# A change to a kernel

A Trainium2 kernel in raw Bass. Each change is traced through the code before it is run; then its result is given, and at the end why.

## The inputs

From the reference program:

~~~python
D_MODEL = 1024
BATCH = 1
SEQ = 2048
DEPTH = 1
PLE_DIM = 256
HG_HEADS = 8
HG_KEY = 128
HG_VAL = 128
HG_KWIDTH = HG_HEADS * HG_KEY
HG_WIDTH = HG_HEADS * HG_VAL
HG_CHUNK = 64
S5_GROUP = 16
S5_WIDTH = 512
S5_GROUPS = S5_WIDTH // S5_GROUP
S5_STATE = 64
DT_MIN = 0.001
DT_MAX = 0.1
NORM_EPS = 1e-6
IN_SIZES = (HG_KWIDTH, HG_KWIDTH, HG_WIDTH, HG_WIDTH, S5_WIDTH, S5_WIDTH, D_MODEL, D_MODEL)
IN_COLS = HG_KWIDTH * 2 + HG_WIDTH * 2 + S5_WIDTH * 2 + D_MODEL * 2
kernel_name = "hybrid_hgrn2_s5_gated_block"
_drawn_inputs = setup_inputs
def setup_inputs(seed: int = 0) -> dict:
    key = jax.random.key(seed)
    ks = jax.random.split(key, 24)
    n = lambda k, shape, scale: jax.random.normal(k, shape, jnp.float32) * scale
    L, G, N, C = DEPTH, S5_GROUPS, S5_STATE, S5_GROUP
    a_im_base = jnp.pi * jnp.arange(N, dtype=jnp.float32)
    return {
        "x": n(ks[0], (BATCH, SEQ, D_MODEL), 1.0),
        "p": n(ks[1], (DEPTH, BATCH, SEQ, PLE_DIM), 1.0),
        "norm_g": 1.0 + n(ks[2], (L, D_MODEL), 0.02),
        "w_in": n(ks[3], (L, D_MODEL, IN_COLS), D_MODEL ** -0.5),
        "hg_lb": n(ks[4], (DEPTH + 1, HG_KWIDTH), 0.1),
        "hg_norm_g": 1.0 + n(ks[5], (L, HG_WIDTH), 0.02),
        "w_o_hg": n(ks[6], (L, HG_WIDTH, D_MODEL), HG_WIDTH ** -0.5),
        "s5_a_re": -0.5 + n(ks[7], (L, G, N), 0.01),
        "s5_a_im": a_im_base[None, None, :] + n(ks[8], (L, G, N), 0.01),
        "s5_log_dt": jax.random.uniform(ks[9], (L, G), jnp.float32, math.log(DT_MIN), math.log(DT_MAX)),
        "s5_b_re": n(ks[10], (L, G, N, C), (2.0 * C) ** -0.5),
        "s5_b_im": n(ks[11], (L, G, N, C), (2.0 * C) ** -0.5),
        "s5_c_re": n(ks[12], (L, G, C, N), N ** -0.5),
        "s5_c_im": n(ks[13], (L, G, C, N), N ** -0.5),
        "s5_d": n(ks[14], (L, G, C), 1.0),
        "w_glu": n(ks[15], (L, S5_WIDTH, 2 * S5_WIDTH), S5_WIDTH ** -0.5),
        "b_glu": n(ks[16], (L, 2 * S5_WIDTH), 0.01),
        "w_o_s5": n(ks[17], (L, S5_WIDTH, D_MODEL), S5_WIDTH ** -0.5),
        "w_out": n(ks[18], (L, D_MODEL, D_MODEL), D_MODEL ** -0.5),
        "ple_norm_g": 1.0 + n(ks[19], (L, D_MODEL), 0.02),
        "w_ple": n(ks[20], (L, PLE_DIM, D_MODEL), PLE_DIM ** -0.5),
        "w_ple_gate": n(ks[21], (L, D_MODEL, D_MODEL), D_MODEL ** -0.5),
        "final_norm_g": 1.0 + n(ks[22], (D_MODEL,), 0.02),
    }
def setup_inputs(seed=0):
    import zlib
    import numpy as np
    out = dict(_drawn_inputs(seed))
    spreads = {}
    factors = {'norm_g': 4.389,
     'hg_norm_g': 60.724,
     's5_a_re': 64.0,
     's5_a_im': 52.616,
     's5_log_dt': 53.472,
     's5_b_re': 64.0,
     's5_b_im': 64.0,
     's5_c_re': 64.0,
     's5_c_im': 64.0,
     'b_glu': 168.24,
     'ple_norm_g': 200.0,
     'final_norm_g': 22.472,
     'p': 3.542,
     'w_ple': 3.544,
     'w_ple_gate': 5.042}
    for name, (base, spread) in spreads.items():
        noise = np.random.default_rng([zlib.crc32(name.encode()), seed]).standard_normal(out[name].shape)
        drawn = base * np.exp(spread * noise) if base else spread * noise
        out[name] = __import__('jax').numpy.asarray(drawn.astype(out[name].dtype))
    for name, factor in factors.items():
        out[name] = (out[name] * factor).astype(out[name].dtype)
    return out
~~~

## The kernel

This version passes the check below. Parts that the changes do not touch are left out, as marked.

~~~python
from contextlib import ExitStack
import concourse.bass as bass
from concourse import mybir
F32 = mybir.dt.float32
F32R = mybir.dt.float32r
U32 = mybir.dt.uint32
ALU = mybir.AluOpType
ACT = mybir.ActivationFunctionType
ds = bass.ds
P = 128
SEQ = 2048
D = 1024
KT = D // P
TT = 512
NT = SEQ // TT
HEADS = 8
CH = 64
NCH = TT // CH
NPAIR = TT // P
# ... lines 20 to 25 left out
GC = 16
NS = 64
SC = 8
NCK = SEQ // SC
# ... lines 30 to 43 left out
    def sb(self, name, shape, dt=F32):
        return self.stack.enter_context(self.nc.sbuf_tensor(f"{self.tag}_{name}", shape, dt))
    def ps(self, name, shape=(P, TT)):
        return self.stack.enter_context(self.nc.psum_tensor(f"{self.tag}_{name}", list(shape), F32))
    def sem(self, name):
        s = self.stack.enter_context(self.nc.semaphore(f"{self.tag}_{name}"))
        self.nums.append(s.num)
        return s
# ... lines 52 to 68 left out
    for half, src in enumerate(blocks):
# ... lines 70 to 74 left out
    for half in range(2):
        sp.wait_ge(c["prefetched"][half], 16 * number + 16)
        sp.sem_inc(raw_in[half], 16)
def phase_norm_in(nc, c, a, u_hi, u_lo):
    FIRST = 4
    with Bufs(nc, "n0") as m:
# ... lines 81 to 83 left out
        u = m.sb("u", [P, 4, TT])
        lb2 = m.sb("lb2", [P, 2, HEADS])
        lbm = m.sb("lbm", [P, HEADS])
        lbs = m.sb("lbs", [P, HEADS])
        ms = m.ps("ms", (P, NT, TT))
        first_in, x_in = [m.sem(f"first_in{i}") for i in range(FIRST)], [m.sem(f"x_in{i}") for i in range(1, NT)]
        small_in = m.sem("small_in")
        sq_done, ms_done, ln_done, rstd_done = (m.sem(n) for n in ("sq", "ms", "ln", "rstd"))
        u_done, hi_done, lo_done = (m.sem(n) for n in ("u", "hi", "lo"))
        ones_done, lb_done, lbe_done = m.sem("ones"), m.sem("lb"), m.sem("lbe")
        mk = m.sem("masks")
        block = m.block()
        @block.sync
        def _(sp):
            for i in range(FIRST):
                ks = slice(i * KT // FIRST, (i + 1) * KT // FIRST)
                sp.dma_start(xs[:, 0, ks], a["x"][:, ks, 0:TT]).then_inc(first_in[i], 16)
            for dst, src in ((c["norm_g"][:], a["norm_g"]), (c["ple_g"][:], a["ple_norm_g"]),
                             (c["fin_g"][:], a["final_norm_g"]), (c["hg_g"][:], a["hg_norm_g"]),
                             (c["b_glu"][:], a["b_glu"]), (lb2[:], a["hg_lb"])):
                sp.dma_start(dst, src).then_inc(small_in, 16)
            for t in range(1, NT):
                if t >= 3:
                    sp.wait_ge(u_done, KT * (t - 2))
                sp.dma_start(xs[:, t % 3], a["x"][:, :, t * TT:(t + 1) * TT]).then_inc(x_in[t - 1], 16)
            prefetch(sp, c, [a["w_in"][FB], a["w_in"][GB]])
        @block.gpsimd
        def _(pool):
            pool.memset(c["ones"][:], 1.0).then_inc(ones_done, 1)
            pool.memset(c["ident"][:], 0.0).then_inc(mk, 1)
            pool.memset(c["causal"][:], 1.0).then_inc(mk, 1)
            pool.memset(c["restart"][:], 1.0).then_inc(mk, 1)
            pool.wait_ge(mk, 3)
            pool.affine_select(out=c["ident"][:], in_=c["ident"][:], compare_op=ALU.not_equal, fill=1.0,
                               base=0, pattern=[[-1, P]], channel_multiplier=1).then_inc(mk, 1)
# ... lines 119 to 126 stand in the diff
            for n in range(NT * KT):
                t, k = n // KT, n % KT
                pe.wait_ge(sq_done, n + 1)
                pe.matmul(ms[:, t], c["ones"][:], sq[:, n % 2], start=k == 0, stop=k == KT - 1).then_inc(ms_done, 1)
        @block.scalar
        def _(act):
            def square(n):
                t, k = n // KT, n % KT
                if t == 0 and k % (KT // FIRST) == 0:
                    act.wait_ge(first_in[k // (KT // FIRST)], 16)
                elif k == 0:
                    act.wait_ge(x_in[t - 1], 16)
                if n >= 2:
                    act.wait_ge(ms_done, n - 1)
                act.activation(sq[:, n % 2], xs[:, t % 3, k], ACT.Square).then_inc(sq_done, 1)
            def one_over_rms(t):
                act.wait_ge(ms_done, KT * (t + 1))
                if t >= 2:
                    act.wait_ge(u_done, KT * (t - 1))
                act.activation(rstd[:, t % 2], ms[:, t], ACT.Ln, scale=1.0 / D, bias=c["eps"][:]).then_inc(ln_done, 1)
                act.wait_ge(ln_done, t + 1)
                act.activation(rstd[:, t % 2], rstd[:, t % 2], ACT.Exp, scale=-0.5).then_inc(rstd_done, 1)
            for k in range(KT):
                square(k)
            act.preload_act_table_set("natural_log_exp_and_others")
            act.wait_ge(lb_done, 1)
            one_over_rms(0)
            act.wait_ge(lb_done, 3)
            act.activation(lb2[:], lb2[:], ACT.Exp).then_inc(lbe_done, 1)
            for t in range(NT):
                for k in range(KT):
                    n = t * KT + k
                    act.wait_ge(u_done, n + 1)
                    act.activation(u_hi[:, k, t * TT:(t + 1) * TT], u[:, n % 4], ACT.Copy).then_inc(hi_done, 1)
                    if t + 1 < NT and k < KT // 2:
# ... lines 162 to 166 left out
        def _(dve):
            def split_lo(n):
                t, k = n // KT, n % KT
                dve.wait_ge(hi_done, n + 1)
                at = slice(t * TT, (t + 1) * TT)
                dve.tensor_tensor(u_lo[:, k, at], u[:, n % 4], u_hi[:, k, at].bitcast(F32), ALU.subtract).then_inc(lo_done, 1)
            dve.memset(c["eps"][:], EPS).then_inc(lb_done, 1)
            dve.wait_ge(small_in, 16 * 6)
            dve.tensor_tensor(lbm[:], lb2[:, 0], lb2[:, 1], ALU.max).then_inc(lb_done, 1)
            dve.wait_ge(lb_done, 2)
            dve.tensor_tensor(lb2[:], lb2[:], lbm[:].rearrange("p (a h) -> p a h", a=1).to_broadcast([P, 2, HEADS]),
                              ALU.subtract).then_inc(lb_done, 1)
            for t in range(NT):
                dve.wait_ge(rstd_done, t + 1)
                for k in range(KT):
                    n = t * KT + k
                    if n >= 4:
                        dve.wait_ge(lo_done, n - 3)
                    dve.scalar_tensor_tensor(u[:, n % 4], xs[:, t % 3, k], c["norm_g"][:, k:k + 1], rstd[:, t % 2],
                                             ALU.mult, ALU.mult).then_inc(u_done, 1)
                    if n >= 2:
                        split_lo(n - 2)
                if t == 0:
                    dve.wait_ge(lbe_done, 1)
                    dve.tensor_tensor(lbs[:], lb2[:, 0], lb2[:, 1], ALU.add).then_inc(lb_done, 1)
                    dve.wait_ge(lb_done, 4)
                    dve.reciprocal(lbs[:], lbs[:]).then_inc(lb_done, 1)
                    dve.wait_ge(lb_done, 5)
                    dve.tensor_tensor(c["lb"][:], lb2[:, 0], lbs[:], ALU.mult).then_inc(lb_done, 1)
                    dve.wait_ge(lb_done, 6)
                    dve.tensor_scalar(c["omlb"][:], c["lb"][:], -1.0, 1.0, ALU.mult, ALU.add).then_inc(lb_done, 1)
                    dve.tensor_scalar(c["nomlb"][:], c["lb"][:], 1.0, None, ALU.subtract).then_inc(lb_done, 1)
            split_lo(NT * KT - 2)
            split_lo(NT * KT - 1)
def phase_hgrn(nc, c, a, u_hi, u_lo):
    STEPS = HEADS * NT
    KIND = [FB, GB, IB, QB]
    with Bufs(nc, "hg") as m:
        raw = c["raw"]
        w_hi = m.sb("w_hi", [P, 4, KT, P], F32R)
        w_lo = m.sb("w_lo", [P, 4, KT, P], F32R)
# ... lines 208 to 215 stand in the diff
        ivn = m.sb("ivn", [P, NPAIR, P])
        sT = m.sb("sT", [P, NPAIR, P])
        osq = m.sb("osq", [P, TT])
# ... lines 219 to 225 stand in the diff
        pf, pg, pi, pq = (m.ps(n) for n in ("pf", "pg", "pi", "pq"))
        pk, pv, psc, po = (m.ps(n) for n in ("pk", "pv", "psc", "po"))
        raw_in = [m.sem(f"raw_in{i}") for i in range(2)]
        w_hi_done, w_lo_done, proj_done = m.sem("w_hi"), m.sem("w_lo"), m.sem("proj")
        turned, kv_done, o_done, ms_done = (m.sem(n) for n in ("turned", "kv", "o", "ms"))
        sigf, sigg, iv_done, lf_done = (m.sem(n) for n in ("sigf", "sigg", "ivc", "lfd"))
        coef_done, e2_done, e1_done = m.sem("coefd"), m.sem("e2"), m.sem("e1")
        ivn_done, osq_done, ln_done, rstd_done = (m.sem(n) for n in ("ivn", "osqd", "ln", "rstdd"))
# ... lines 234 to 240 stand in the diff
        def heads(engine, head):
            head(0, True, False)
            with engine.Fori(1, HEADS - 1) as h:
                head(h, False, False)
            head(HEADS - 1, False, True)
        @block.sync
        def _(sp):
            def head(h, first, last):
                for kind in range(2 if first else 0, 4):
                    sp.wait_ge(w_lo_done, h * 4 + kind - 1)
                    sp.dma_start(raw[:, kind % 2], a["w_in"][ds(h + KIND[kind], 1)].rearrange("a p k c -> (a p) k c")
                                 ).then_inc(raw_in[kind % 2], 16)
            prefetched(sp, c, 0, raw_in)
            heads(sp, head)
            sp.wait_ge(w_lo_done, HEADS * 4)
            prefetch(sp, c, [a["w_in"][UB], a["w_in"][UB + 1]])
            sp.wait_ge(y_done, STEPS)
            sp.dma_start(a["o_gated"][HEADS - 1, :, (NT - 1) * TT:], y[:]).then_inc(last_out, 16)
            sp.wait_ge(last_out, 16)
        @block.gpsimd
        def _(pool):
            def head(h, first, last):
                for t in range(NT - 1 if last else NT):
                    pool.wait_ge(y_done, h * NT + t + 1)
                    pool.dma_start(a["o_gated"][ds(h, 1), :, t * TT:(t + 1) * TT].rearrange("a p n -> (a p) n"),
                                   y[:]).then_inc(o_out, 16)
            pool.memset(sT[:], 0.0).then_inc(zeroed, 1)
            heads(pool, head)
            pool.wait_ge(o_out, 16 * STEPS - 16)
        @block.tensor
        def _(pe):
            def project(n, t, kind, new_weights):
                if new_weights:
                    pe.wait_ge(w_lo_done, n + kind + 1)
                out = (pf, pg, pi, pq)[kind]
                at = slice(t * TT, (t + 1) * TT)
                for k in range(KT):
                    ins = split_matmuls(pe, out[:], w_hi[:, kind, k], w_lo[:, kind, k], u_hi[:, k, at], u_lo[:, k, at],
# ... lines 279 to 319 stand in the diff
                pe.matmul(psc[:], ones_r[:], osq_lo[:], start=False, stop=True).then_inc(ms_done, 1)
            def head(h, first, last):
                for t in range(NT):
                    n = h * NT + t
                    recur = not (first and t == 0)
                    if recur:
                        pe.wait_ge(sigf, n)
                    project(n, t, 0, t == 0)
                    if recur:
                        turn(n - 1, first and t == 1)
                        pe.wait_ge(sg_done, n)
                    project(n, t, 1, t == 0)
                    if recur:
                        outer(n - 1)
                    project(n, t, 2, t == 0)
                    if recur:
                        attend(n - 1, first and t == 1)
                    project(n, t, 3, t == 0)
                    if recur:
                        mean_square(n - 1)
            heads(pe, head)
            turn(STEPS - 1, False)
            outer(STEPS - 1)
            attend(STEPS - 1, False)
            mean_square(STEPS - 1)
        @block.scalar
        def _(act):
            def round_weights(h, kind):
                act.wait_ge(raw_in[kind % 2], (h * 2 + kind // 2 + 1) * 16)
                act.activation(w_hi[:, kind], raw[:, kind % 2], ACT.Copy).then_inc(w_hi_done, 1)
            def turned_iv(s):
                act.wait_ge(turned, s * 3 * NPAIR + 2 * NPAIR)
                act.activation(ivn[:].rearrange("p a n -> p (a n)"), pv[:], ACT.Copy).then_inc(ivn_done, 1)
            def norm(s, first):
                act.wait_ge(o_done, (s + 1) * NPAIR)
                if not first:
                    act.wait_ge(yn_done, s)
                act.activation(osq[:], po[:], ACT.Square).then_inc(osq_done, 1)
# ... lines 358 to 360 left out
                act.activation(osq[:], psc[:], ACT.Ln, scale=1.0 / P, bias=c["eps"][:]).then_inc(ln_done, 1)
                act.wait_ge(ln_done, s + 1)
                act.activation(osq[:], osq[:], ACT.Exp, scale=-0.5).then_inc(rstd_done, 1)
            def head(h, first, last):
                for t in range(NT):
# ... lines 366 to 369 left out
                    if recur:
                        act.wait_ge(ke_done, n)
                    act.activation(sig[:], pf[:], ACT.Sigmoid).then_inc(sigf, 1)
                    if split:
                        round_weights(h + 1, 0)
                    if recur:
                        turned_iv(n - 1)
                    act.wait_ge(proj_done, n * 4 + 2)
                    if not first or t >= 2:
                        act.wait_ge(y_done, n - 1)
                    act.activation(sg[:, t % 2], pg[:], ACT.Sigmoid).then_inc(sigg, 1)
                    act.preload_act_table_set("natural_log_exp_and_others")
                    act.wait_ge(lfin_done, n + 1)
                    act.activation(lf[:], lf[:], ACT.Ln).then_inc(lf_done, 1)
                    if split:
                        round_weights(h + 1, 1)
                    act.wait_ge(arg_done, n + 1)
                    act.activation(coef[:], coef[:], ACT.Exp).then_inc(coef_done, 1)
                    act.wait_ge(d_done, n + 1)
                    act.activation(b[:], lf[:], ACT.Exp, scale=-1.0).then_inc(e2_done, 1)
                    act.activation(lf[:], lf[:], ACT.Exp).then_inc(e1_done, 1)
                    act.wait_ge(proj_done, n * 4 + 3)
                    act.activation(iv[:], pi[:], ACT.Copy).then_inc(iv_done, 1)
                    if split:
                        round_weights(h + 1, 2)
                    if recur:
                        norm(n - 1, first and t == 1)
                    if split:
                        act.wait_ge(proj_done, n * 4 + 4)
                        round_weights(h + 1, 3)
            act.activation(ones_r[:], c["ones"][:], ACT.Copy).then_inc(ones_done, 1)
            for kind in range(4):
                round_weights(0, kind)
            heads(act, head)
            turned_iv(STEPS - 1)
            norm(STEPS - 1, False)
        @block.vector
        def _(dve):
# ... lines 408 to 413 stand in the diff
                dve.tensor_tensor(w_lo[:, kind], raw[:, kind % 2], w_hi[:, kind].bitcast(F32),
                                  ALU.subtract).then_inc(w_lo_done, 1)
            def turned_scores(s):
                dve.wait_ge(turned, (s + 1) * 3 * NPAIR)
                dve.tensor_copy(ken[:].rearrange("p a n -> p (a n)"), pk[:]).then_inc(ken_done, 1)
# ... lines 419 to 438 stand in the diff
            def gate(s, h, t):
                dve.wait_ge(rstd_done, s + 1)
                if not (isinstance(s, int) and s == 0):
                    dve.wait_ge(o_out, s * 16)
                dve.scalar_tensor_tensor(y[:], po[:], c["hg_g"][:, ds(h, 1)], osq[:], ALU.mult, ALU.mult).then_inc(yn_done, 1)
                dve.wait_ge(yn_done, s + 1)
                dve.tensor_tensor(y[:], y[:], sg[:, t % 2], ALU.mult).then_inc(y_done, 1)
            def head(h, first, last):
                for t in range(NT):
                    n = h * NT + t
                    recur = not (first and t == 0)
                    split = t == NT - 1 and not last
                    if recur:
                        dve.wait_ge(qe_done, n)
                    dve.wait_ge(sigf, n + 1)
                    dve.tensor_scalar(lf[:], sig[:], c["omlb"][:, ds(h, 1)], c["lb"][:, ds(h, 1)], ALU.mult,
                                      ALU.add).then_inc(lfin_done, 1)
                    if split:
                        split_weights(h + 1, 0)
                    if recur:
                        turned_scores(n - 1)
                        carry_state(n - 1, t == 1)
                    dve.wait_ge(sigg, n + 1)
                    dve.tensor_tensor(sg[:, t % 2], pg[:], sg[:, t % 2], ALU.mult).then_inc(sg_done, 1)
                    dve.wait_ge(lf_done, n + 1)
                    dve.tensor_tensor_scan(b[:], c["restart"][:], lf[:], 0.0, ALU.mult, ALU.add).then_inc(scan_done, 1)
                    if split:
                        split_weights(h + 1, 1)
                    dve.wait_ge(scan_done, n + 1)
                    dve.wait_ge(r_done, 2 * n + 1)
                    dve.tensor_tensor(col(R[:, 1:NCH + 1]), ends, mids, ALU.subtract).then_inc(r_done, 1)
                    dve.wait_ge(r_done, 2 * n + 2)
                    dve.tensor_tensor(col(coef[:]), col(R[:, 0:NCH]), mids, ALU.add).then_inc(arg_done, 1)
                    dve.tensor_tensor(chunks(lf), chunks(b), mids.to_broadcast([P, NCH, CH]), ALU.subtract).then_inc(d_done, 1)
# ... lines 473 to 490 stand in the diff
            dve.wait_ge(zeroed, 1)
            heads(dve, head)
            turned_scores(STEPS - 1)
            carry_state(STEPS - 1, False)
            split_square(STEPS - 1)
            gate(STEPS - 1, HEADS - 1, NT - 1)
def phase_s5(nc, c, a, u_hi, u_lo):
    NB, U_BLOCKS, Z_BLOCKS = 24, S5KT, 2 * S5KT
    NL = 2 * SC + 1
    NW = NCK // NT
    with Bufs(nc, "s5") as m:
        raw = c["raw"]
        w_hi = m.sb("w_hi", [P, 2, KT, P], F32R)
        w_lo = m.sb("w_lo", [P, 2, KT, P], F32R)
        stage = m.sb("stage", [P, NT, TT])
        are, aim, dt = m.sb("are", [P, PAIRS]), m.sb("aim", [P, PAIRS]), m.sb("dt", [P, PAIRS])
        bre, bim = m.sb("bre", [P, PAIRS, GC]), m.sb("bim", [P, PAIRS, GC])
        cre, cim = m.sb("cre", [P, PAIRS, GC]), m.sb("cim", [P, PAIRS, GC])
        dd = m.sb("dd", [GC, 2, PAIRS])
        kk = m.sb("kk", [P, NL])
        nn = m.sb("nn", [P, NCK])
        adt, turns = m.sb("adt", [P, PAIRS]), m.sb("turns", [P, PAIRS])
        mag, tn = m.sb("mag", [P, PAIRS, NL]), m.sb("tn", [P, PAIRS, NL])
        lr, li = m.sb("lr", [P, PAIRS, NL]), m.sb("li", [P, PAIRS, NL])
        den, nr = m.sb("den", [P, PAIRS]), m.sb("nr", [P, PAIRS])
        sr, si, st = m.sb("sr", [P, PAIRS]), m.sb("si", [P, PAIRS]), m.sb("st", [P, PAIRS])
        rho = m.sb("rho", [P, PAIRS])
        f_hi, f_lo = m.sb("f_hi", [P, PAIRS]), m.sb("f_lo", [P, PAIRS])
        bb = m.sb("bb", [P, 2, GC])
        X = m.sb("X", [P, 2, SC, GC])
        Z = m.sb("Z", [P, 2, SC + 1, GC])
        mt = m.sb("mt", [P, SC + 1, GC])
        w_in_t = m.sb("w_in_t", [P, 2, P])
        msb = m.sb("msb", [GC, 2, SC, GC])
# ... lines 525 to 532 left out
        py = [m.ps(f"py{q}") for q in range(2)]
# ... lines 534 to 537 left out
        sig_done, staged, stored = m.sem("sig"), m.sem("staged"), m.pool_dma_sem("stored")
# ... lines 539 to 541 left out
        xz_done, turned_done, msb_done, intra_in = m.sem("xz"), m.sem("turned"), m.sem("msb_d"), m.sem("intra_in")
# ... lines 543 to 558 left out
        def _(sp):
            def load_weights(b, r):
                sp.dma_start(raw[:, r], a["w_in"][ds(b + UB, 1)].rearrange("a p k c -> (a p) k c")).then_inc(raw_in[r], 16)
            def load_u(p, r):
                for q in range(2):
                    src = a["us"][ds(p * 2 + q, 1)].rearrange("a c j n -> (a j) c n")
                    sp.dma_start(U[:, r, q], src).then_inc(u_in[r], 16)
            def body(b, p, r, first, last):
# ... lines 567 to 579 left out
                for j in range(SC):
                    rows = slice(j * GC, (j + 1) * GC)
                    sp.dma_start(w_intra[rows, r, :, j * GC:P], msb[:, :, 0:SC - j].rearrange("c q j d -> c q (j d)")
                                 ).then_inc(intra_in, 16)
            prefetched(sp, c, 1, raw_in)
            for dst, src in ((are[:], a["s5_a_re"]), (aim[:], a["s5_a_im"]), (bre[:], a["s5_b_re"]), (bim[:], a["s5_b_im"]),
                             (cre[:], a["s5_c_re"]), (cim[:], a["s5_c_im"]), (dd[:], a["s5_d"]),
                             (dt[0:NS], a["s5_log_dt"][0:1].to_broadcast([NS, PAIRS])),
                             (dt[NS:P], a["s5_log_dt"][1:2].to_broadcast([NS, PAIRS]))):
# ... lines 589 to 597 left out
        def _(pool):
# ... lines 599 to 607 left out
            def store_y(p, r):
                pool.wait_ge(gelu_done, p + 1)
                for q in range(2):
                    dst = a["ys"][ds(p * 2 + q, 1)].rearrange("a c j n -> (a j) c n")
                    pool.dma_start(dst, ysb[:, r, q]).then_inc(ys_out[r], 16)
            def body(b, p, r, first, last):
                if p is not None and not first:
                    store_y(p - 1, 1 - r)
                for t in range(NT):
# ... lines 617 to 620 left out
                    else:
                        out = a["silu_z"][b - U_BLOCKS:b - U_BLOCKS + 1] if p is None else a["gates"][ds(p, 1)]
# ... lines 623 to 630 left out
        def _(pe):
            def project(b, r, t, first, ks=range(KT)):
                if not first and ks[0] == 0:
                    pe.wait_ge(staged, (b - 1) * NT + t + 1)
                at = slice(t * TT, (t + 1) * TT)
                for k in ks:
                    ins = split_matmuls(pe, ps[t][:], w_hi[:, r, k], w_lo[:, r, k], u_hi[:, k, at], u_lo[:, k, at],
                                        k == 0, k == KT - 1)
                if ks[-1] == KT - 1:
                    ins.then_inc(proj_done, 1)
            def body(b, p, r, first, last):
# ... lines 642 to 645 left out
                if p is not None:
# ... lines 647 to 649 left out
                    for q in range(2):
                        pe.transpose(px[:, q * P:(q + 1) * P], X[:, q].rearrange("p j c -> p (j c)"), c["ident"][:])
                    for q in range(2):
                        rows = slice(q * NS, (q + 1) * NS)
                        for k in range(2):
                            ins = pe.matmul(py[q][0:GC, NCK:NCK + P], bb[rows, k],
                                            Z[rows, k, 0:SC].rearrange("p j c -> p (j c)"), start=k == 0, stop=k == 1)
                    ins.then_inc(mats_done, 1)
                project(b, r, 1, head, range(3, KT))
                project(b, r, 2, head, range(0, 2))
                if p is not None:
# ... lines 661 to 664 left out
                    for k in range(2):
                        for q in range(2):
                            ins = pe.matmul(pin[q * NS:(q + 1) * NS, k * NCK:(k + 1) * NCK], w_in_t[:, k, q * NS:(q + 1) * NS],
                                            U[:, r, q], start=True, stop=True)
                    ins.then_inc(pin_done, 1)
                project(b, r, 2, head, range(2, KT))
                project(b, r, 3, head)
                if p is not None:
# ... lines 673 to 676 left out
                    for k in range(2):
                        for q in range(2):
                            rows = slice(q * NS, (q + 1) * NS)
                            ins = pe.matmul(py[q][:, 0:NCK], Z[rows, k, 1:SC + 1].rearrange("p j c -> p (j c)"),
                                            Hp[rows, k], start=False, stop=k == 1)
                    ins.then_inc(y_done, 1)
            slots(pe, body)
        @block.scalar
        def _(act):
            n_par = [0]
            def par(ins):
                n_par[0] += 1
                ins.then_inc(par_act, 1)
# ... lines 690 to 692 left out
            def gelu(p, r):
# ... lines 694 to 696 left out
                for q in range(2):
                    ins = act.activation(ysb[:, r, q], py[q][:, 0:NCK], ACT.Gelu_apprx_tanh)
                ins.then_inc(gelu_done, 1)
# ... lines 700 to 732 left out
        def _(dve):
            def split_weights(b, r):
                dve.wait_ge(w_hi_done, b + 1)
                dve.tensor_tensor(w_lo[:, r], raw[:, r], w_hi[:, r].bitcast(F32), ALU.subtract).then_inc(w_lo_done, 1)
            n_par = [0]
            def par(ins):
                n_par[0] += 1
                ins.then_inc(par_dve, 1)
                dve.wait_ge(par_dve, n_par[0])
            def parameters():
                bk = lambda x: x[:].rearrange("p (a b) -> p a b", b=1).to_broadcast([P, PAIRS, NL])
                bn = kk[:].rearrange("p (a b) -> p a b", a=1).to_broadcast([P, PAIRS, NL])
# ... lines 745 to 751 left out
                par(dve.tensor_scalar(li[:], tn[:], MAGIC, MAGIC, ALU.add, ALU.subtract))
                par(dve.tensor_tensor(tn[:], tn[:], li[:], ALU.subtract))
                par(dve.tensor_scalar(lr[:], tn[:], 0.25, None, ALU.add))
                par(dve.tensor_scalar(li[:], lr[:], MAGIC, MAGIC, ALU.add, ALU.subtract))
                dve.tensor_tensor(lr[:], lr[:], li[:], ALU.subtract).then_inc(chain, 1)
                dve.wait_ge(chain, 1)
                par(dve.tensor_copy(li[:], tn[:]))
                par(dve.tensor_scalar(f_hi[:], at(tn, SC), 192.0, 192.0, ALU.add, ALU.subtract))
                par(dve.tensor_tensor(f_lo[:], at(tn, SC), f_hi[:], ALU.subtract))
# ... lines 761 to 766 left out
                par(dve.tensor_tensor(den[:], den[:], st[:], ALU.add))
                par(dve.reciprocal(den[:], den[:]))
                par(dve.tensor_scalar(nr[:], at(lr, 1), 1.0, None, ALU.subtract))
                par(dve.tensor_tensor(sr[:], nr[:], are[:], ALU.mult))
                par(dve.tensor_tensor(st[:], at(li, 1), aim[:], ALU.mult))
                par(dve.tensor_tensor(sr[:], sr[:], st[:], ALU.add))
# ... lines 773 to 775 left out
                par(dve.tensor_tensor(si[:], si[:], st[:], ALU.subtract))
                par(dve.tensor_tensor(si[:], si[:], den[:], ALU.mult))
            LINKS = 38
            def pair(p, r, first):
                n = [0]
                def link(ins):
                    n[0] += 1
                    ins.then_inc(chain, 1)
                    dve.wait_ge(chain, p * LINKS + (n[0] + 1))
                pc = ds(p, 1)
                power = lambda x, j0, nj: x[:, pc, j0:j0 + nj].rearrange("p a j -> p j a").to_broadcast([P, nj, GC])
                chan = lambda x, nj: x.to_broadcast([P, nj, GC])
                sin, cos = trig[:, 0], trig[:, 1]
                def matrices():
# ... lines 790 to 793 left out
                    link(dve.scalar_tensor_tensor(bb[:, 0], flat(bre), sr[:, pc], mt[:, 0], ALU.mult, ALU.subtract))
                    link(dve.tensor_scalar(mt[:, 0], flat(bim), sr[:, pc], None, ALU.mult))
                    link(dve.scalar_tensor_tensor(bb[:, 1], flat(bre), si[:, pc], mt[:, 0], ALU.mult, ALU.add))
# ... lines 797 to 799 left out
                    link(dve.tensor_tensor(X[:, 0], X[:, 0], mt[:, 0:SC], ALU.subtract))
                    link(dve.tensor_tensor(X[:, 1], power(lr, rev, SC), chan(bb[:, 1:2], SC), ALU.mult))
                    link(dve.tensor_tensor(mt[:, 0:SC], power(li, rev, SC), chan(bb[:, 0:1], SC), ALU.mult))
                    link(dve.tensor_tensor(X[:, 1], X[:, 1], mt[:, 0:SC], ALU.add))
                    link(dve.tensor_tensor(Z[:, 0], power(lr, 0, SC + 1), chan(cre[:, pc], SC + 1), ALU.mult))
                    link(dve.tensor_tensor(mt[:], power(li, 0, SC + 1), chan(cim[:, pc], SC + 1), ALU.mult))
                    link(dve.tensor_tensor(Z[:, 0], Z[:, 0], mt[:], ALU.subtract))
                    link(dve.tensor_tensor(Z[:, 1], power(lr, 0, SC + 1), chan(cim[:, pc], SC + 1), ALU.mult))
                    link(dve.tensor_tensor(mt[:], power(li, 0, SC + 1), chan(cre[:, pc], SC + 1), ALU.mult))
                    link(dve.scalar_tensor_tensor(Z[:, 1].rearrange("p j c -> p (j c)"), Z[:, 1].rearrange("p j c -> p (j c)"),
                                                  -1.0, mt[:].rearrange("p j c -> p (j c)"), ALU.mult, ALU.subtract))
                    dve.sem_inc(xz_done, 1)
                def angles():
                    link(dve.tensor_scalar(t1[:], nn[:], f_hi[:, pc], None, ALU.mult))
                    link(dve.tensor_scalar(t2[:], t1[:], MAGIC, MAGIC, ALU.add, ALU.subtract))
                    link(dve.tensor_tensor(t1[:], t1[:], t2[:], ALU.subtract))
                    link(dve.scalar_tensor_tensor(t1[:], nn[:], f_lo[:, pc], t1[:], ALU.mult, ALU.add))
                    link(dve.tensor_scalar(t2[:], t1[:], MAGIC, MAGIC, ALU.add, ALU.subtract))
                    link(dve.tensor_tensor(sin, t1[:], t2[:], ALU.subtract))
                    link(dve.tensor_scalar(t1[:], sin, 0.25, None, ALU.add))
                    link(dve.tensor_scalar(t2[:], t1[:], MAGIC, MAGIC, ALU.add, ALU.subtract))
                    dve.tensor_tensor(cos, t1[:], t2[:], ALU.subtract).then_inc(ang_done, 1)
                def taps():
# ... lines 823 to 825 left out
                    for q in range(2):
                        src = py[q][0:GC, NCK:NCK + P]
                        dve.tensor_copy(msb[:, q, 1:SC].rearrange("c j d -> c (j d)"), src[:, GC:P])
                        dve.scalar_tensor_tensor(msb[:, q, 0], c["ident"][0:GC, 0:GC], dd[:, q, pc], src[:, 0:GC],
                                                 ALU.mult, ALU.add).then_inc(msb_done, 1)
                def states():
# ... lines 832 to 836 left out
                    link(dve.tensor_tensor(xt[:, 0], xt[:, 0], t1[:], ALU.add))
                    link(dve.tensor_tensor(xt[:, 1], im, cos, ALU.mult))
                    link(dve.tensor_tensor(t2[:], re, sin, ALU.mult))
                    link(dve.tensor_tensor(xt[:, 1], xt[:, 1], t2[:], ALU.subtract))
                    for k in range(2):
                        link(dve.tensor_tensor_scan(xt[:, k], rho[:, pc].to_broadcast([P, NCK]), xt[:, k], 0.0, ALU.mult, ALU.add))
# ... lines 843 to 845 left out
                    link(dve.tensor_tensor(Hp[:, 0, 1:], Hp[:, 0, 1:], t1[:, 0:last], ALU.subtract))
                    link(dve.tensor_tensor(Hp[:, 1, 1:], xt[:, 0, 0:last], sin[:, 0:last], ALU.mult))
                    link(dve.tensor_tensor(t2[:, 0:last], xt[:, 1, 0:last], cos[:, 0:last], ALU.mult))
                    link(dve.tensor_tensor(Hp[:, 1, 1:], Hp[:, 1, 1:], t2[:, 0:last], ALU.add))
                    assert n[0] == LINKS
                    dve.sem_inc(hp_done, 1)
                return matrices, angles, taps, states
            def body(b, p, r, first, last):
                if p is not None:
                    matrices, angles, taps, states = pair(p, r, first)
# ... lines 856 to 866 left out
                if p is not None:
                    taps()
                    states()
# ... lines 870 to 875 left out
        self.bank, self.use = bank, use
def phase_tail(nc, c, a):
# ... lines 878 to 887 left out
    with Bufs(nc, "t") as m:
# ... lines 889 to 916 left out
        r_set, r_hi_done, r_done = m.sem("r_set"), m.sem("r_hi"), m.sem("r_done")
# ... lines 918 to 944 left out
        def following(sec, body, t, i, by):
# ... lines 946 to 950 left out
            both = seq + nxt
            return both[at + by] if at + by < len(both) else None
# ... lines 953 to 971 left out
        def y_source(k, t):
            return a["ys"].rearrange("(k g) c j n -> k (g c) j n", k=S5KT)[k, :, :, ds(t * (TT // SC), TT // SC)]
        @block.sync
        def _(sp):
# ... lines 976 to 980 left out
            def load_ein(sec, i, t_data):
                src, js = {"glu": (a["silu_z"], [i]), "os5": (a["gates"][KT:2 * KT], [2 * i, 2 * i + 1]),
                           "ohg": (a["gates"][0:KT], [i])}.get(sec, (None, []))
                for j in js:
# ... lines 985 to 989 left out
                    sp.dma_start(ein[:, quarter], src[j, :, ds(t_data * TT, TT)]).then_inc(ein_in[quarter], 16)
# ... lines 991 to 1026 left out
        def _(pool):
            def load_xa(n, half, what, k, t):
# ... lines 1029 to 1032 left out
                elif what == "o":
                    src = a["o_gated"][k, :, ds(t * TT, TT)]
                else:
                    src = a["p"][:, k, ds(t * TT, TT)]
                pool.dma_start(xa[:, half], src).then_inc(xa_in[half], 16)
            def load_h(t):
                pool.dma_start(h[:], a["x"][:, :, ds(t * TT, TT)]).then_inc(h_in, 16)
            def store(t):
                for k in range(KT):
                    pool.wait_ge(fin_done, t * KT + k + 1)
                    pool.sem_inc(pool_waits, 1)
                    pool.dma_start(a["out"][k, :, ds(t * TT, TT)], h[:, k]).then_inc(stored, 16)
# ... lines 1045 to 1082 left out
        def _(pe):
# ... lines 1084 to 1088 left out
            def unit(sec, t, body, u, i, first, last):
                pe.wait_ge(w_lo_done, u + 1)
                kt, half = KTS[sec], parity(sec, body, t, i)
                def input_ready(k):
                    if sec == "ohg":
                        pe.wait_ge(x_lo_done, x_number(t - 1, not first, "o", k)[0] + 1)
                    elif sec == "out":
                        pe.wait_ge(r_done, r_index("ohg", t, body, k) + 1)
                    elif sec == "os5":
                        pe.wait_ge(r_done, r_index("glu", t, body, k) + 1)
# ... lines 1099 to 1103 left out
                for bl in range(KT // kt):
# ... lines 1105 to 1108 left out
                    for k in range(kt):
                        if i == 0 and bl == 0:
                            input_ready(k)
                        at = slice((bl * kt + k) * P, (bl * kt + k + 1) * P)
                        ins = split_matmuls(pe, ps[x.bank][:], w_hi[:, half, at], w_lo[:, half, at], hi[:, k], lo[:, k],
                                            k == 0, k == kt - 1)
                    ins.then_inc(filled[x.bank], 1)
# ... lines 1116 to 1122 left out
        def _(act):
# ... lines 1124 to 1154 left out
            def unit(sec, t, body, u, i, first, last):
                blocks = KT // KTS[sec]
                for bl in range(blocks):
# ... lines 1158 to 1180 left out
                    elif sec == "pgate":
                        act.wait_ge(filled[x.bank], x.use + 1)
                        n, half = r_index(sec, t, body, j), slot(sec, body, j, "r")
                        act.wait_ge(r_done, n - 1)
# ... lines 1185 to 1187 left out
                        act.wait_ge(r_done, n + 1)
# ... lines 1189 to 1208 left out
        def _(dve):
            def split_weights(number, half):
                dve.wait_ge(w_hi_done, number + 1)
                dve.tensor_tensor(w_lo[:, half], raw[:, half], w_hi[:, half].bitcast(F32), ALU.subtract).then_inc(w_lo_done, 1)
            def hi_number(sec, t, body, j):
                return j if not body else t * 12 + (4 + (0 if sec == "ohg" else 8) + j)
            def split_r(sec, t, body, j):
                half, buf = slot(sec, body, j, "r"), acts_z if sec == "glu" else acts_b
                dve.wait_ge(r_hi_done, hi_number(sec, t, body, j) + 1)
                dve.tensor_tensor(buf[1][:, j], r[:, half], buf[0][:, j].bitcast(F32), ALU.subtract).then_inc(r_done, 1)
            def add_square(number, start, sums):
# ... lines 1220 to 1224 left out
                else:
                    dve.wait_ge(summed, number)
                    dve.tensor_tensor(sumsq[:], sumsq[:], sq[:], ALU.add).then_inc(summed, 1)
# ... lines 1228 to 1234 left out
            def split_norm(t, k):
                dve.wait_ge(n_hi_done, t * KT + k + 1)
                dve.tensor_tensor(acts_a[1][:, k], xn[:, k % 2], acts_a[0][:, k].bitcast(F32), ALU.subtract).then_inc(n_lo_done, 1)
            def unit(sec, t, body, u, i, first, last):
# ... lines 1239 to 1247 left out
                for bl in range(blocks):
# ... lines 1249 to 1251 left out
                    if sec == "glu" and bl == 1:
                        n, half = r_index(sec, t, body, i), slot(sec, body, i, "r")
                        gate = tile(sec, t, j - 1, body)
                        if body or i >= 2:
                            dve.wait_ge(r_done, n - 1)
                        dve.wait_ge(drained[gate.bank], gate.use + 1)
                        dve.wait_ge(filled[x.bank], x.use + 1)
                        dve.scalar_tensor_tensor(r[:, half], p_, c["b_glu"][:, i:i + 1], sgb[:, i % 2], ALU.add, ALU.mult
# ... lines 1260 to 1270 left out
                    elif sec == "ohg":
                        n, half = r_index(sec, t, body, j), slot(sec, body, j, "r")
                        dve.wait_ge(r_done, n - 1)
# ... lines 1274 to 1277 left out
                        dve.tensor_tensor(r[:, half], r[:, half], mp[:, j], ALU.add).then_inc(r_set, 1)
                        while_rounded()
                        split_r(sec, t, body, j)
                    elif sec == "out":
# ... lines 1282 to 1284 left out
                        dve.tensor_tensor(h[:, j], p_, h[:, j], ALU.add).then_inc(drained[x.bank], 1)
                        add_square(t * 16 + j, j == 0, t * 2)
                    elif sec == "pgate":
# ... lines 1288 to 1291 left out
                        dve.tensor_tensor(h[:, j], h[:, j], r[:, half], ALU.add).then_inc(r_done, 1)
# ... lines 1293 to 1301 left out
            def split_x(t, body, what, k):
# ... lines 1303 to 1309 left out
                dve.tensor_tensor(lo, src, hi, ALU.subtract).then_inc(x_lo_done, 1)
# ... lines 1311 to 1322 left out
def build(nc, a):
    with ExitStack() as keep, Bufs(nc, "c") as m:
        Bufs.keep = keep
        c = dict(norm_g=m.sb("norm_g", [P, KT]), ple_g=m.sb("ple_g", [P, KT]), fin_g=m.sb("fin_g", [P, KT]),
                 hg_g=m.sb("hg_g", [P, HEADS]), b_glu=m.sb("b_glu", [P, KT]), lb=m.sb("lb", [P, HEADS]),
                 omlb=m.sb("omlb", [P, HEADS]), nomlb=m.sb("nomlb", [P, HEADS]), eps=m.sb("eps", [P, 1]),
                 ones=m.sb("ones", [P, P]), ident=m.sb("ident", [P, P]), causal=m.sb("causal", [P, P]),
# ... lines 1330 to 1356 left out
    half = glu.shape[0] // 2
# ... lines 1358 to 1378 left out
~~~

## The check

Each version is built for the chip and then run in the instruction-level simulator with its race detector on. The run must end, and the outputs must be finite and agree with the reference within bounds. A version can fail by a data race, a semaphore race, a deadlock, NaN or inf, wrong values, a read of memory that it has not written, or a refusal by the build. The simulator fills memory that was never written with NaN and refuses most reads of bytes that still belong to an earlier tile. The race detector takes semaphore waits and drains, with what follows from them, as order. Queue order serves between TensorE's matmuls and transposes, except in the row-tile case below; on another engine it does not order a compute instruction's write after an earlier compute instruction's read, whatever the distance. It also counts as data races, when nothing orders them, two engines on one PSUM bank and 32-partition quadrant, reads included; two matmuls from different row tiles of one tiling mode into one bank and quadrant; and two Pool instructions in which different Q7 cores both read or both write the same 16 partitions, the cores being counted from each operand's start partition. A wait on an engine's compute instruction covers its earlier compute instructions. Most reads of SBUF or PSUM bytes last written under another tensor's name are refused, padding included.

## Change 1, to the kernel above

~~~diff
--- before.py
+++ after.py
@@ -119,8 +119,6 @@
             pool.affine_select(out=c["causal"][:], in_=c["causal"][:], compare_op=ALU.is_ge, fill=0.0,
                                base=0, pattern=[[1, P]], channel_multiplier=-1).then_inc(mk, 1)
             pool.memset(c["restart"][:].rearrange("p (n j) -> p n j", j=CH)[:, :, 0:1], 0.0).then_inc(mk, 1)
-            pool.wait_ge(mk, 5)
-            pool.memset(c["causal"][0:CH, CH:P], 0.0).then_inc(mk, 1)
         @block.tensor
         def _(pe):
             pe.wait_ge(ones_done, 1)
@@ -208,8 +206,8 @@
         sig = m.sb("sig", [P, TT])
         lf = m.sb("lf", [P, TT])
         b = m.sb("b", [P, TT])
-        qe = m.sb("qe", [P, TT])
-        ke = m.sb("ke", [P, TT])
+        qe = m.sb("qe", [P, NPAIR, 3, CH])
+        ke = m.sb("ke", [P, NPAIR, 3, CH])
         iv = m.sb("iv", [P, TT])
         sg = m.sb("sg", [P, 2, TT])
         ken = m.sb("ken", [P, NPAIR, P])
@@ -219,7 +217,7 @@
         osq_hi, osq_lo = m.sb("osq_hi", [P, TT], F32R), m.sb("osq_lo", [P, TT], F32R)
         ones_r = m.sb("ones_r", [P, P], F32R)
         y = m.sb("y", [P, TT])
-        S = m.sb("S", [P, NCH, P])
+        S = m.sb("S", [P, NPAIR, P])
         G = m.sb("G", [P, P])
         R = m.sb("R", [P, NCH + 1])
         coef = m.sb("coef", [P, NCH])
@@ -234,7 +232,8 @@
         ken_done, masked, states, sg_done = (m.sem(n) for n in ("kend", "masked", "states", "sgd"))
         lfin_done, scan_done, arg_done, d_done = (m.sem(n) for n in ("lfin", "scan", "arg", "d"))
         ke_done, qe_done, yn_done, y_done = (m.sem(n) for n in ("ked", "qed", "yn", "yd"))
-        r_done, g_done = m.sem("r"), m.sem("g")
+        k_near_done, k_far_done, q_near_done, q_far_done = (m.sem(n) for n in ("knear", "kfar", "qnear", "qfar"))
+        r_done, g_done, psc_zeroed = m.sem("r"), m.sem("g"), m.sem("psc_zeroed")
         osq_hi_done, osq_lo_done, ones_done = m.sem("osq_hi_d"), m.sem("osq_lo_d"), m.sem("ones_d")
         zeroed, o_out, last_out = m.sem("zeroed"), m.pool_dma_sem("o_out"), m.sem("last_out")
         block = m.block()
@@ -279,41 +278,39 @@
                                         k == 0, k == KT - 1)
                 ins.then_inc(proj_done, 1)
             def turn(s, first):
-                pe.wait_ge(ke_done, s + 1)
+                pe.wait_ge(k_far_done, s + 1)
                 if not first:
-                    pe.wait_ge(g_done, s * NCH)
+                    pe.wait_ge(g_done, s * NPAIR)
                 for p in range(NPAIR):
                     at = slice(p * P, (p + 1) * P)
-                    pe.transpose(pk[:, at], ke[:, at], c["ident"][:]).then_inc(turned, 1)
+                    pe.transpose(pk[:, at], ke[:, p, 1:3].rearrange("p a j -> p (a j)"), c["ident"][:]).then_inc(turned, 1)
                 pe.wait_ge(iv_done, s + 1)
                 for p in range(NPAIR):
                     at = slice(p * P, (p + 1) * P)
                     pe.transpose(pv[:, at], iv[:, at], c["ident"][:]).then_inc(turned, 1)
-                pe.wait_ge(qe_done, s + 1)
+                pe.wait_ge(q_far_done, s + 1)
+                pe.wait_ge(psc_zeroed, 1)
                 if not first:
                     pe.wait_ge(ln_done, s)
                 for p in range(NPAIR):
-                    at = slice(p * P, (p + 1) * P)
-                    pe.matmul(psc[:, at], ke[:, at], qe[:, at], start=True, stop=True).then_inc(turned, 1)
+                    near, both = slice(p * P + CH, (p + 1) * P), slice(p * P, (p + 1) * P)
+                    pe.matmul(psc[0:CH, both], ke[:, p, 0], qe[:, p, 0:2].rearrange("p a j -> p (a j)"), start=True, stop=True)
+                    pe.matmul(psc[CH:P, near], ke[:, p, 2], qe[:, p, 2], start=True, stop=True).then_inc(turned, 1)
             def outer(s):
                 pe.wait_ge(ken_done, s + 1)
                 pe.wait_ge(ivn_done, s + 1)
-                for j in range(NCH):
-                    rows = slice(j % 2 * CH, j % 2 * CH + CH)
-                    out = (pk, pv)[j % 2][:, j // 2 * P:j // 2 * P + P]
-                    ins = pe.matmul(out, ken[rows, j // 2], ivn[rows, j // 2], start=True, stop=True)
-                ins.then_inc(kv_done, 1)
+                for p in range(NPAIR):
+                    pe.matmul(pk[:, p * P:(p + 1) * P], ken[:, p], ivn[:, p], start=True, stop=True).then_inc(kv_done, 1)
             def attend(s, first):
                 pe.wait_ge(masked, s + 1)
                 if not first:
                     pe.wait_ge(yn_done, s)
                 for p in range(NPAIR):
-                    for j in (2 * p, 2 * p + 1):
-                        pe.wait_ge(states, s * NCH + j + 1)
-                        at = slice(j * CH, (j + 1) * CH)
-                        pe.matmul(po[:, at], S[:, j], qe[:, at], start=j % 2 == 0, stop=False, skip_group_check=True)
-                    pe.matmul(po[:, p * P:(p + 1) * P], ivn[:, p], sT[:, p], start=False, stop=True,
-                              skip_group_check=True).then_inc(o_done, 1)
+                    pe.wait_ge(states, s * NPAIR + p + 1)
+                    at = slice(p * P, (p + 1) * P)
+                    pe.matmul(po[:, at], S[:, p], qe[:, p, 0:2].rearrange("p a j -> p (a j)"), start=True, stop=False,
+                              skip_group_check=True)
+                    pe.matmul(po[:, at], ivn[:, p], sT[:, p], start=False, stop=True, skip_group_check=True).then_inc(o_done, 1)
             def mean_square(s):
                 pe.wait_ge(osq_lo_done, s + 1)
                 pe.matmul(psc[:], ones_r[:], osq_hi[:], start=True, stop=False)
@@ -408,6 +405,8 @@
             mids = b[:].rearrange("p (n j) -> p n j", j=CH)[:, :, CH // 2 - 1:CH // 2]
             ends = b[:].rearrange("p (n j) -> p n j", j=CH)[:, :, CH - 1:CH]
             chunks = lambda x: x[:].rearrange("p (n j) -> p n j", j=CH)
+            half = lambda x, i: x[:].rearrange("p (a b j) -> p a b j", b=2, j=CH)[:, :, i]
+            second = coef[:].rearrange("p (a b) -> p a b", b=2)[:, :, 1:2].to_broadcast([P, NPAIR, CH])
             col = lambda x: x.rearrange("p (n a) -> p n a", a=1)
             def split_weights(h, kind):
                 dve.wait_ge(w_hi_done, h * 4 + kind + 1)
@@ -419,20 +418,18 @@
                 dve.copy_predicated(sT[:], c["causal"][:].rearrange("p (a n) -> p a n", a=1).to_broadcast([P, NPAIR, P]).bitcast(U32),
                                     psc[:].rearrange("p (a n) -> p a n", a=NPAIR)).then_inc(masked, 1)
             def carry_state(s, new_head):
-                dve.wait_ge(kv_done, s + 1)
-                for j in range(NCH):
-                    kv = (pk, pv)[j % 2][:, j // 2 * P:j // 2 * P + P]
-                    if new_head and j == 0:
+                for p in range(NPAIR):
+                    kv = pk[:, p * P:(p + 1) * P]
+                    if new_head and p == 0:
                         dve.memset(S[:, 0], 0.0).then_inc(states, 1)
-                        dve.wait_ge(states, s * NCH + 1)
+                        dve.wait_ge(kv_done, s * NPAIR + 1)
                         dve.tensor_copy(G[:], kv).then_inc(g_done, 1)
                         continue
-                    if j == 0:
-                        dve.wait_ge(coef_done, s + 1)
-                    dve.wait_ge(g_done, s * NCH + j)
-                    dve.tensor_scalar(S[:, j], G[:], coef[:, j:j + 1], None, ALU.mult).then_inc(states, 1)
-                    dve.wait_ge(states, s * NCH + j + 1)
-                    dve.tensor_tensor(G[:], kv, S[:, j], ALU.add).then_inc(g_done, 1)
+                    dve.wait_ge(g_done, s * NPAIR + p)
+                    dve.tensor_scalar(S[:, p], G[:], coef[:, 2 * p:2 * p + 1], None, ALU.mult).then_inc(states, 1)
+                    dve.wait_ge(states, s * NPAIR + p + 1)
+                    dve.wait_ge(kv_done, s * NPAIR + p + 1)
+                    dve.scalar_tensor_tensor(G[:], S[:, p], coef[:, 2 * p + 1:2 * p + 2], kv, ALU.mult, ALU.add).then_inc(g_done, 1)
             def split_square(s):
                 dve.wait_ge(osq_hi_done, s + 1)
                 dve.tensor_tensor(osq_lo[:], osq[:], osq_hi[:].bitcast(F32), ALU.subtract).then_inc(osq_lo_done, 1)
@@ -473,18 +470,28 @@
                     dve.wait_ge(arg_done, n + 1)
                     dve.tensor_copy(R[:, 0:1], R[:, NCH:NCH + 1]).then_inc(r_done, 1)
                     dve.wait_ge(e2_done, n + 1)
-                    dve.scalar_tensor_tensor(ke[:], sig[:], 1.0, b[:], ALU.subtract, ALU.mult).then_inc(ke_done, 1)
+                    dve.scalar_tensor_tensor(ke[:, :, 0], half(sig, 0), 1.0, half(b, 0), ALU.subtract, ALU.mult).then_inc(k_near_done, 1)
+                    dve.scalar_tensor_tensor(ke[:, :, 2], half(sig, 1), 1.0, half(b, 1), ALU.subtract, ALU.mult).then_inc(ke_done, 1)
+                    dve.wait_ge(k_near_done, n + 1)
+                    dve.wait_ge(coef_done, n + 1)
+                    dve.tensor_tensor(ke[:, :, 1], ke[:, :, 0], second, ALU.mult).then_inc(k_far_done, 1)
                     if split:
                         split_weights(h + 1, 2)
                     if recur:
                         split_square(n - 1)
                     dve.wait_ge(proj_done, n * 4 + 4)
                     dve.wait_ge(e1_done, n + 1)
-                    dve.scalar_tensor_tensor(qe[:], pq[:], c["nomlb"][:, ds(h, 1)], lf[:], ALU.mult, ALU.mult).then_inc(qe_done, 1)
+                    dve.scalar_tensor_tensor(qe[:, :, 2], half(pq, 1), c["nomlb"][:, ds(h, 1)], half(lf, 1), ALU.mult, ALU.mult
+                                             ).then_inc(q_near_done, 1)
+                    dve.scalar_tensor_tensor(qe[:, :, 0], half(pq, 0), c["nomlb"][:, ds(h, 1)], half(lf, 0), ALU.mult, ALU.mult
+                                             ).then_inc(qe_done, 1)
+                    dve.wait_ge(q_near_done, n + 1)
+                    dve.tensor_tensor(qe[:, :, 1], qe[:, :, 2], second, ALU.mult).then_inc(q_far_done, 1)
                     if recur:
                         gate(n - 1, h - 1 if t == 0 else h, (t - 1) % NT)
                     if split:
                         split_weights(h + 1, 3)
+            dve.memset(psc[:], 0.0).then_inc(psc_zeroed, 1)
             for kind in range(4):
                 split_weights(0, kind)
             dve.memset(R[:], 0.0).then_inc(r_done, 1)
~~~

### Trace

1. The hunks.
- Hunk 1: drops Pool's `wait_ge(mk, 5)` and the memset of `causal[0:CH, CH:P]`.
- Hunk 2: `qe`, `ke` become [P, 4, 3, 64].
- Hunk 3: `S` becomes [P, 4, 128].
- Hunk 4: new semaphores `k_near_done`, `k_far_done`, `q_near_done`, `q_far_done`, `psc_zeroed`.
- Hunk 5: `turn` waits on `k_far_done`, `g_done >= s*4`, `q_far_done`, `psc_zeroed`, and writes `psc` with two matmuls a pair; `outer` writes only `pk`, with `kv_done` once a pair; `attend` uses one state a pair.
- Hunk 6: helpers `half`, `second`.
- Hunk 7: `carry_state` loops over 4 pairs, waits on `kv_done` per pair, and drops the `states` wait after the memset and the `coef_done` wait.
- Hunk 8: `ke` and `qe` in three writes each; a start-up memset of `psc`.

2. PSUM layout. `m.ps` gives shape (P, TT) = 128 x 512 fp32, 2 KiB a partition. The Trainium skill, page "PSUM — Partial Sum Buffer", gives 8 banks of 2 KiB. The eight tensors `pf, pg, pi, pq, pk, pv, psc, po` take one bank each, so all of `pk` is one bank.

3. `outer` against `carry_state`, s = 0 (inside n = 1). TensorE issues four matmuls into `pk[:, 0:128]`, `[128:256]`, `[256:384]`, `[384:512]`. The output has M = 128, so all four quadrants are written. Each matmul carries `.then_inc(kv_done, 1)`, giving values 1, 2, 3, 4. The only waits are `ken_done >= 1` and `ivn_done >= 1`, ahead of the loop.
VectorE calls `carry_state(0, True)`. At p = 0 it runs `dve.wait_ge(kv_done, s * NPAIR + 1)`, which is 1, then `dve.tensor_copy(G[:], kv)` reads `pk[:, 0:128]` on all partitions.
Does anything order that read against matmuls p = 1..3? The read waits only for matmul 0. The later matmuls wait for nothing that follows the copy: `ken_done` comes from `turned_scores`, earlier on VectorE, and `g_done` is only waited in the next `turn`. The columns differ, but the bank and quadrants are the same. The same skill page states that a different address in one bank x quadrant still collides, and the check counts two engines on one bank and quadrant as a data race. The old code had a single increment after the last matmul and `dve.wait_ge(kv_done, s + 1)`; that wait went with the rewrite. The access is unordered on every schedule.

4. The same for later trips. With s = 0, p = 1 the wait is `kv_done >= 2` while matmuls 2 and 3 are uncovered; p = 2 waits 3 and leaves matmul 3; only p = 3 (wait 4) is clean. For s = 13: waits 53..56. For s = 31: waits 125..128. Three reads of every step conflict.

5. Earlier events: the start-up `dve.memset(psc[:], 0.0)`. It is an fp32 write by VectorE to PSUM, which is legal. TensorE waits `psc_zeroed >= 1` before the first `psc` matmul. It gives `psc[64:128, p*128:p*128+64]` a writer before the first `copy_predicated` reads the whole bank; later `mean_square` fills the bank. The mask is 0 there (column < partition), so those values are not copied. Closed.

6. The two `psc` matmuls. First: lhsT `ke[:, p, 0]` is [128, 64], rhs `qe[:, p, 0:2]` is [128, 128], out [64, 128] at partition 0. Second: [128, 64] by [128, 64] into partitions 64..127. Both operands start at partition 0, so both are one row tile with different column tiles. `start=True` on each clears bits only and nothing accumulates. `turned` still gets 4 + 4 + 4 = 12 a step, which matches `s * 3 * NPAIR + 2 * NPAIR` and `(s + 1) * 3 * NPAIR`. Only the second matmul increments; the wait on it covers the first.

7. Transposes. `ke[:, p, 1:3]` is 128 contiguous elements. `k_far_done` is raised by the third `ke` write and covers the earlier two. `ke[:, :, 1]` reads `ke[:, :, 0]` after `wait_ge(k_near_done, n + 1)` and `coef` after `wait_ge(coef_done, n + 1)`. `qe[:, :, 1]` likewise follows `q_near_done`. Each new semaphore rises once a step from VectorE alone, so no wait is ambiguous.

8. Overwrites of `ke` and `qe` in step n. `turn(n-1)` reads them; VectorE has passed `turned >= n*12` in `turned_scores(n-1)`. `attend(n-1)` reads `qe[:, p, 0:2]`; the `qe` writes follow `proj_done >= n*4 + 4`, raised by `project(n, t, 3)`, which TensorE issues after `attend(n-1)`. `sig` is read by both `ke` writes, and ScalarE waits on `ke_done`, raised by the second. `lf` is read by both `qe` writes, and `dve.wait_ge(qe_done, n)` refers to the later one. All ordered.

9. `coef`. ScalarE's Exp of step n-1 was awaited by VectorE in step n-1 (`coef_done >= n`), before `carry_state(n-1)`, so the dropped wait is replaced. The rewrite `col(coef[:])` in step n follows the last read in `carry_state(n-1)`, the p = 3 `scalar_tensor_tensor` that raises `g_done`. It comes after `wait_ge(scan_done, n + 1)`, whose instruction is later on VectorE and covers it. The read through `second` in step n-1 is covered the same way.

10. Counts. `states` and `g_done` rise 4 a step, in both branches. `turn(s)` waits `g_done >= 4s`, met by `carry_state(s-1)`; for s = 31 that is 124. `attend(31)` waits up to 128. No wait exceeds its supply and no cycle appears: `carry_state(s)` needs `outer(s)`, which needs `ken_done`, raised just before. The dropped `states` wait after `memset(S[:, 0])` guarded no data: the copy touches `G` and `pk`. For a new head, the write of `G` follows the previous step's last `G` write, covered by waits on later VectorE instructions.

11. Mask and arithmetic. Without the memset, `causal` is the full 128 x 128 triangle. The upper right block now receives `ke0 . qe1`, where `qe1 = qe2 * coef[2p+1]`, the decay from mid to mid. The state update is `S*coef[2p+1] + kv`, with `kv` built from `ke0*coef[2p+1]` and `ke2`. This equals two old chunk steps. No printed line waits for `mk >= 6`; the end of the phase and `m.block()` are left out.

12. Space. `qe` and `ke` grow 1 KiB each, `S` shrinks from 4 KiB to 2 KiB: no net change. `half(pq, i)` is a [128, 4, 64] PSUM read, the only PSUM input of its instruction, as is `kv` in the state update.

13. Weighing. Steps 5 to 12 close, and the arithmetic agrees with the old scheme. Step 3 gives a conflict that is certain: VectorE reads bank `pk` after `kv_done >= 1` while TensorE's remaining three matmuls into that bank and those quadrants are unordered. It is met in the first `carry_state`, in step n = 1 of head 0. The forecast is a data race, a PSUM bank conflict on `pk`.

Verdict before the run: it fails with a data race (chance of passing: 4 in 100).

### Result

The version failed with a data race.

~~~text
PsumBankConflict: PSUM bank conflict (core 0): DVE READ(hg_pk) and the earlier PE WRITE(hg_pk) both use PSUM bank 4, partitions 0-31, and nothing orders them: the earlier instruction is PE instruction #196 and engine DVE is only synchronized with PE instructions through #193.
Prior Instruction I-782 :  PE Matmult out=[dt.float32@hg_pk_set+384:[[512, 128], [1, 128]]] in=[dt.float32@hg_ivn_set+384:[[512, 128], [1, 128]], dt.float32@hg_ken_set+384:[[512, 128], [1, 128]]] start_tensor_calc=True stop_tensor_calc=True tile_size=(128, 128) tile_position=(0, 0)  update:S[hg_kv]++1
Current Instruction I-2874 : DVE TensorCopy wait:S[hg_kv]>=1 out=[dt.float32@hg_G_set:[[128, 128], [1, 128]]] in=[dt.float32@hg_pk_set:[[512, 128], [1, 128]]]  update:S[hg_g]++1
~~~

## Trying a fix

Step 3 found this fault, and step 4 its repeats. The DVE TensorCopy of `hg_pk` waits `hg_kv` >= 1, which reaches PE #193; matmul #196, into columns from 384 of bank 4, is the fourth of `outer` and stays unordered. All reads in `carry_state` must wait for all four matmuls.

~~~diff
--- before.py
+++ after.py
@@ -423,5 +423,5 @@
                     if new_head and p == 0:
                         dve.memset(S[:, 0], 0.0).then_inc(states, 1)
-                        dve.wait_ge(kv_done, s * NPAIR + 1)
+                        dve.wait_ge(kv_done, (s + 1) * NPAIR)
                         dve.tensor_copy(G[:], kv).then_inc(g_done, 1)
                         continue
@@ -429,5 +429,5 @@
                     dve.tensor_scalar(S[:, p], G[:], coef[:, 2 * p:2 * p + 1], None, ALU.mult).then_inc(states, 1)
                     dve.wait_ge(states, s * NPAIR + p + 1)
-                    dve.wait_ge(kv_done, s * NPAIR + p + 1)
+                    dve.wait_ge(kv_done, (s + 1) * NPAIR)
                     dve.scalar_tensor_tensor(G[:], S[:, p], coef[:, 2 * p + 1:2 * p + 2], kv, ALU.mult, ALU.add).then_inc(g_done, 1)
             def split_square(s):
~~~

Each step supplies four `kv_done` increments, so both waits are met exactly, at 128 in the last step, before any read of `pk`. `outer(s)` waits for nothing inside `carry_state(s)`, so no cycle arises. The memset of `S[:, 0]` still follows `attend(s - 1)` through the `turned` wait. The next `turn` waits for `g_done`. The remaining risk is a hidden fault in left-out lines or the numerics of the merged pair. Chance of passing: 88 in 100.

The patched version passed the check.

The run confirms that waiting for all four matmuls before `carry_state` reads `pk` orders those reads against the matmuls of `outer`; the patched version was not run on a chip. The patch cures the fault and keeps the change. It gives up only the read of a finished slice while later matmuls run. The scaling into `S[:, 0]` still precedes the wait. The four increments a step remain, though no wait uses a partial count. The printed code shows no other place to mend.

## Why change 1 failed

The deciding rule is stated by the Trainium skill, page "PSUM — Partial Sum Buffer": two engines must be kept apart by bank and quadrant, not by address.

The kernel before the change was protected by one increment after the last matmul and one wait ahead of all the reads.

By that page a chip would be harmed too (not run): where the accesses overlap in time, it raises `PSUM_COLLISION` and the reader mostly gets wrong data.

The trace in hindsight. Step 3 decided it, and the message reports the last of the matmuls that it left uncovered. Step 9 holds: the scan of step n follows `carry_state(n-1)` on VectorE, so the wait for it covers the reads of `coef`. Step 7 is too broad in "Each new semaphore rises once a step": `psc_zeroed` rises once in all, at the start-up memset, which harms nothing because `turn` waits only for 1. Step 11 rested on left-out lines for the end of the phase. The patched version keeps the code of steps 5 to 12 apart from the two `kv_done` waits, so its pass bears out the mask, the arithmetic and the dropped waits in the simulator. Step 4's later conflicts were not shown by a run of their own.

To carry over. When one wait for a group of matmuls is split into per-slice waits, check whether the slices share a PSUM bank and quadrant: a read of a finished slice must still be ordered against every other matmul into that bank and quadrant, either by waiting for that matmul or by making that matmul wait for the read.
